# A change to a kernel

A Trainium2 kernel in raw Bass. Each change is traced through the code before it is run; then its result is given, and at the end why.

## The inputs

From the reference program:

~~~python
D_MODEL = 2048
BATCH = 1
SEQ = 256
DEPTH = 1
DEC_BATCH = 8
DEC_SEQ = 4
PAST_LEN = 256
PAGE_SIZE = 128
GDN_HEADS = 8
GDN_DK = 128
GDN_DV = 128
GDN_CONV = 4
GDN_CHUNK = 64
GDN_QK_W = GDN_HEADS * GDN_DK
GDN_V_W = GDN_HEADS * GDN_DV
DSA_HEADS = 8
DSA_KV_HEADS = 2
DSA_HEAD_DIM = 128
IDX_HEADS = 8
IDX_DIM = 64
IDX_SCALE = IDX_HEADS ** -0.5 * IDX_DIM ** -0.5
DSA_TOPK = 256
Q_BLOCK = 128
ROPE_THETA = 500000.0
ROPE_FRACTION = 4
D_FF = 5632
FFN_CONV = 3
NORM_EPS = 1e-6
kernel_name = "hybrid_gdn_dsa_convffn_decode_step"
~~~

The reference program's inputs, by name, type and shape:

~~~text
x_prompt: float32 [1, 256, 2048]
x_sample: float32 [8, 4, 2048]
c_prompt: float32 [1, 2048]
c_sample: float32 [8, 2048]
cache_k: float32 [1, 20, 128, 2, 128]
cache_v: float32 [1, 20, 128, 2, 128]
cache_idx_k: float32 [1, 20, 128, 64]
page_table: int32 [8, 2]
state_gdn: float32 [1, 8, 8, 128, 128]
state_gdn_conv: float32 [1, 8, 3, 3072]
state_ffn_conv: float32 [1, 8, 2, 11264]
w_ada: float32 [1, 2048, 12288]
b_ada: float32 [1, 12288]
g_norm1: float32 [1, 2048]
w_in: float32 [1, 2048, 10328]
w_gdn_conv: float32 [1, 4, 3072]
a_log: float32 [1, 8]
dt_bias: float32 [1, 8]
g_gdn_norm: float32 [1, 128]
w_gdn_out: float32 [1, 1024, 2048]
w_dsa_out: float32 [1, 1024, 2048]
w_o: float32 [1, 2048, 2048]
g_norm2: float32 [1, 2048]
w_up: float32 [1, 2048, 11264]
w_ffn_conv: float32 [1, 3, 11264]
b_ffn_conv: float32 [1, 11264]
w_down: float32 [1, 5632, 2048]
g_final: float32 [2048]
~~~

## The kernel

This version passes the check below. Parts that the changes do not touch are left out, as marked.

~~~python
from contextlib import ExitStack
import numpy as np
import concourse.bass as bass
from concourse import mybir
P = 128
D_MODEL, SEQ, DB, TS = 2048, 256, 8, 4
PAGE, PAST, NPOOL = 128, 256, 20
H, DK, CONV = 8, 128, 4
QH, KV, HD = 8, 2, 128
IH, ID = 8, 64
D_FF, FCONV = 5632, 3
ROPE_THETA, EPS = 500000.0, 1e-6
NS = DB * TS
N = SEQ + NS
NC = 1 + DB
NCP = NC + NC % 2
KT = D_MODEL // P
KS, CT = 4, 2
# ... lines 19 to 21 left out
QKV_T, Z_T, DSA_T = 3 * H, H, 16
FT = D_FF // P
FC = 4
NCH = FT // FC
LV = 7
L_S = PAST + TS
# ... lines 28 to 35 left out
V_GF = V_G2 + KT
V_WC = V_GF + KT
V_WF = V_WC + CONV * QKV_T
V_BF = V_WF + FCONV * 2 * FT
V_GN = V_BF + 2 * FT
V_ALL = V_GN + 1
# ... lines 42 to 51 left out
def constants():
# ... lines 53 to 76 left out
    for n, d in enumerate((HD, ID)):
# ... lines 78 to 81 left out
        cos, sin = np.cos(ang).astype(f), np.sin(ang).astype(f)
# ... lines 83 to 96 left out
    sel = np.zeros((P, H), f)
# ... lines 98 to 107 left out
def decoder_step(nc, A, O):
    f32, f32r, i32 = mybir.dt.float32, mybir.dt.float32r, mybir.dt.int32
    ALU, ACT, AX = mybir.AluOpType, mybir.ActivationFunctionType, mybir.AxisListType
    ds = bass.ds
    ctx = ExitStack()
    with ctx:
# ... lines 114 to 117 left out
            def take(self, name, shape, dt=f32):
                size = 4 * int(np.prod(shape[1:]))
                t = nc.alloc_sbuf_tensor_at(name, shape, dt, offset=self.at)
                self.at += (size + 31) // 32 * 32
                return t
        fixed = Place(base0)
        consts = fixed.take("consts", [P, sum(CONST_SIZE.values())])
        cv, off = {}, 0
        for name, size in CONST_SIZE.items():
            cv[name] = consts[:, off:off + size]
            off += size
        ident, ones = cv["ident"], cv["ones"]
        lev = cv["lev"].rearrange("p (l i) -> p l i", l=LV)
        smask = cv["smask"].rearrange("p (m i) -> p m i", m=4)
        maskb = cv["maskb"].rearrange("p (b i) -> p b i", b=DB)
        rope = cv["rope"].rearrange("p (m n) -> p m n", m=4)
        rotm = cv["rotm"].rearrange("p (m n) -> p m n", m=2)
        causal = cv["causal"].rearrange("p (c k) -> p c k", c=2)
        causal_s, sel, eps_c, one_c = cv["causal_s"], cv["sel"], cv["eps"], cv["one"]
        vec = fixed.take("vec", [P, V_ALL])
# ... lines 138 to 162 left out
        qkv = pl.take("qkv", [P, QKV_T, N])
# ... lines 164 to 169 left out
        rows = pl.take("rows", [H, 4, N])
# ... lines 171 to 181 left out
        sq = np_.take("sq", [P, 2, N])
        ht = np_.take("ht", [P, 2, N])
        hf = np_.take("hf", [P, 2, N])
        amul = np_.take("amul", [P, KT, NC])
        c_f = np_.take("c_f", [P, KT, NCP])
# ... lines 187 to 210 stand in the diff
        r_s = gq.take("r_s", [NS, P])
        u_p = gq.take("u_p", [P, P])
        u_s = gq.take("u_s", [NS, P])
        kend = gq.take("kend", [P, 2, P])
        kend_s = gq.take("kend_s", [NS, P])
        kmask = gq.take("kmask", [NS, DB, P])
        qdec = gq.take("qdec", [P, P])
        st_p = gq.take("st_p", [P, P])
        st_in = gp.take("st_in", [P, DB, P])
        st_out = gq.take("st_out", [P, DB, P])
        o_add = gq.take("o_add", [P, NS])
        o_b = gq.take("o_b", [P, N])
        assert gp.at <= rest_at
# ... lines 224 to 281 left out
        for q_ in (pl, gq, dt_, mp, fp):
            assert q_.at <= nc.sbuf_usable_end, (q_.at, nc.sbuf_usable_end)
        bank = [ctx.enter_context(nc.psum_tensor(f"bank{i}", [P, 512], f32)) for i in range(8)]
# ... lines 285 to 295 left out
        c_ready = sem("c_ready")
        sq_ready, sq_used, ssq_ready, rs_ready = sem("sq_ready"), sem("sq_used"), sem("ssq_ready"), sem("rs_ready")
        h_t, h_hi_ready, h_lo_ready = sem("h_t"), sem("h_hi_ready"), sem("h_lo_ready")
        conv_y, conv_used = sem("conv_y"), sem("conv_used")
# ... lines 300 to 307 stand in the diff
        x_done = sem("x_done")
        sil_done, act_ready, down_done = sem("sil_done"), sem("act_ready"), sem("down_done")
        y_ready = sem("y_ready")
        used = [0] * 4
        gbase = {}
        for name, groups, sets in (("ada1", 2 * KT // CT, 2), ("qkv", QKV_T // CT, 2), ("z", Z_T // CT, 2),
                                   ("dsa", DSA_T // CT, 2), ("small", 1, 1), ("ada2", 4 * KT // CT, 1),
# ... lines 315 to 322 left out
        for first, end, size in ((0, BASE["ada2"], RAW), (BASE["ada2"], BASE["out"], RAW_A), (BASE["out"], NSLOTS, RAW)):
# ... lines 324 to 341 left out
        def split_at(name, j, i=0, per=0):
            s_ = BASE[name] + j
            return s_ % (RING_A if BASE["ada2"] <= s_ < BASE["out"] else RING), s_ + i * per
        LO_DVE = BASE["qkv"] // 2
        block = ctx.enter_context(nc.Block())
        @block.sync
        def _(sp):
            def load(r, use, slot):
                sp.wait_ge(raw_free[r], use + 1)
                sp.dma_start(raw[r].rearrange("p k c -> p (k c)"),
                             A["stream"][ds(slot, 1), :, :].rearrange("s p n -> (s p) n")).then_inc(raw_in[r], 16)
            for n, (first, end, size, before) in enumerate(stretches):
                peel = 0
                if n == 2:
                    for r in range(size):
                        if r == RAW_A:
                            sp.wait_ge(X["end"], QH)
# ... lines 359 to 361 left out
                with sp.Fori(peel, loops) as i:
                    for r in range(size):
                        load(r, i + before[r], i * size + (first + r))
                for r in range(end - first - loops * size):
                    load(r, before[r] + loops, first + loops * size + r)
# ... lines 367 to 374 stand in the diff
                pool.sem_inc(raw_free[r], 1)
            pool.sem_inc(ring_free, RING)
            pool.sem_inc(sq_used, 2)
            pool.sem_inc(h_lo_ready, 2)
            def lo(name, j, i=0, per=0):
# ... lines 380 to 382 left out
                nc.gpsimd.tensor_tensor(rest[r], raw[r], w_hi[q].bitcast(f32), ALU.subtract).then_inc(lo_ready, 1)
            def h_rest(base):
                with pool.Fori(0, KT // 2) as i:
                    for s_ in range(2):
                        pool.wait_ge(h_hi_ready, i * 2 + base + s_ + 1)
                        k = i * 2 + s_
                        nc.gpsimd.tensor_tensor(h_lo[:, ds(k, 1), :].rearrange("p k n -> p (k n)"), hf[:, s_, :],
                                                h_hi[:, ds(k, 1), :].rearrange("p k n -> p (k n)").bitcast(f32),
                                                ALU.subtract).then_inc(h_lo_ready, 1)
            def run(name, first, count, per):
                with pool.Fori(0, count // per) as i:
# ... lines 394 to 396 left out
            nc.gpsimd.tensor_tensor(cact[:, :, 1, :], c_f[:, :, :], cact[:, :, 0, :].bitcast(f32), ALU.subtract).then_inc(c_ready, 1)
            with pool.Fori(0, LO_DVE // 4) as i:
# ... lines 399 to 401 left out
            run("qkv", 0, 48 + 16 + 32, 8)
            for j in range(KT // KS):
                lo("small", j)
            run("ada2", 0, 128, 8)
# ... lines 406 to 409 left out
        def _(act):
            A_ = nc.scalar.activation
# ... lines 412 to 417 left out
            act.dma_start(vec[:, :], A["vec"]).then_inc(const_in, 16)
            act.dma_start(heads_v[:, :], A["heads_v"]).then_inc(const_in, 16)
            act.dma_start(ptab[:, :], A["ptab"]).then_inc(X["load"], 16)
            def hi(name, j, i=0, per=0):
                r, use = raw_at(name, j, i, per)
                q, cnt = split_at(name, j, i, per)
                act.wait_ge(raw_in[r], use * 16 + 16)
                act.wait_ge(ring_free, cnt + 1 + (RING - RING_A if name == "ada2" else 0))
                A_(w_hi[q], raw[r], ACT.Copy).then_inc(hi_ready, 1)
# ... lines 427 to 429 left out
            A_(cact[:, :, 0, :], c_f[:, :, :], ACT.Copy).then_inc(c_ready, 1)
            def norm_stats(n):
                with act.Fori(0, KT // 2) as i:
                    for s_ in range(2):
                        if n == 0:
                            for j in range(4):
                                hi("ada1", 4 * s_ + j, i, 8)
                        act.wait_ge(sq_used, i * 2 + n * KT + s_ + 1)
                        A_(sq[:, s_, :], x[:, ds(i * 2 + s_, 1), :].rearrange("p k n -> p (k n)"),
                           ACT.Square).then_inc(sq_ready, 1)
# ... lines 440 to 444 left out
                A_(rsb[:, :], rsb[:, :], ACT.Exp, scale=-0.5).then_inc(rs_ready, 1)
            def h_round(base):
                with act.Fori(0, KT // 2) as i:
                    for s_ in range(2):
                        act.wait_ge(h_t, i * 2 + base + s_ + 1)
                        A_(h_hi[:, ds(i * 2 + s_, 1), :].rearrange("p k n -> p (k n)"), hf[:, s_, :],
                           ACT.Copy).then_inc(h_hi_ready, 1)
# ... lines 452 to 457 left out
            def silu_tiles(g, i=0, per=0):
                for c in range(CT):
# ... lines 460 to 462 left out
                    A_(qkv[:, ds(t, 1), :].rearrange("p k n -> p (k n)"), cy[:, c, :],
                       ACT.Silu).then_inc(conv_used, 1)
            for j in range(LA):
                hi("qkv", j)
            with act.Fori(0, 5) as i:
                for j in range(4):
                    hi("qkv", LA + j, i, 8)
                silu_tiles(0, i, 2)
                for j in range(4):
                    hi("qkv", LA + 4 + j, i, 8)
                silu_tiles(1, i, 2)
            for j in range(4):
                hi("qkv", 40 + LA + j)
            silu_tiles(10)
            for j in range(4):
                hi("qkv", 44 + LA + j)
# ... lines 479 to 487 left out
            for g in range(4):
                for j in range(4):
                    hi("z", LA + 4 * g + j)
                z_tiles(g)
            with act.Fori(0, 3) as i:
                for j in range(8):
                    hi("dsa", LA + j, i, 8)
            for j in range(24 + LA, 32 + 4):
                hi("dsa", j)
            act.wait_ge(small_done, 1)
            A_(sm_t[:, 0, :], sm_a[:, :], ACT.Identity, bias=heads_v[:, 1:2])
            A_(sm_b[:, :], sm_b[:, :], ACT.Exp, scale=-1.0)
            A_(heads_v[:, 0:1], heads_v[:, 0:1], ACT.Exp)
# ... lines 501 to 503 left out
            A_(sm_a[:, :], sm_a[:, :], ACT.Exp, scale=-1.0)
            act.drain()
            A_(sm_a[:, :], sm_a[:, :], ACT.Ln, bias=one_c[0:H, :]).then_inc(row_act, 1)
            act.wait_ge(row_dve, 1)
            A_(rows[:, 2, :], rows[:, 0, :], ACT.Exp)
            A_(rows[:, 3, :], rows[:, 3, :], ACT.Exp, scale=-1.0).then_inc(row_act, 1)
            act.wait_ge(small_done, 1)
            act.dma_start(O["gdn_tail_s"].rearrange("p (t n) -> p t n", t=QKV_T), cst[:, :, HI_S + NS - HI_S:]).then_inc(out_done, 16)
            act.dma_start(O["gdn_tail_p"], cpt[:, :, :].rearrange("p t n -> p (t n)")).then_inc(out_done, 16)
            def g_load(h):
                act.dma_start(st_in[:, :, :].rearrange("p b n -> p (b n)"),
# ... lines 515 to 536 stand in the diff
                        A_(x_s[:, :], bank[4][0:NS, 2 * P:2 * P + NS], ACT.Copy)
                    A_(x_p[:, :, :].rearrange("p c n -> p (c n)"), bank[4][:, 0:2 * P], ACT.Copy).then_inc(G["xs"], 1)
                    hi("ada2", l, h, 8)
                for c in range(2):
                    act.wait_ge(G["rt"], h * 2 + c + 1)
                    if c == 0:
                        A_(r_s[:, :], bank[6][0:NS, P:2 * P], ACT.Copy)
                    A_(r_p[:, :], bank[6][:, 0:P], ACT.Copy).then_inc(G["rs"], 1)
                    act.wait_ge(G["u"], h * 2 + c + 1)
                    if c == 0:
                        A_(u_s[:, :], bank[6][0:NS, P:2 * P], ACT.Copy)
                    A_(u_p[:, :], bank[6][:, 0:P], ACT.Copy).then_inc(G["us"], 1)
                hi("ada2", 7, h, 8)
                act.wait_ge(G["o"], h + 1)
                act.dma_start(O["state_p"][ds(h, 1), :, :].rearrange("h p n -> (h p) n"), st_p[:, :]).then_inc(G["spout"], 16)
                act.dma_start(O["state_s"][ds(h, 1), :, :].rearrange("h p n -> (h p) n"),
# ... lines 553 to 564 stand in the diff
                for b in range(DB):
                    for g in range(PAST // PAGE):
                        pid = act.value_load(ptab[0:1, 2 * b + g:2 * b + g + 1], min_val=0, max_val=NPOOL - 1)
                        act.dma_start(kt_c[:, b, :, PAGE * g:PAGE * (g + 1)],
                                      A["ck"][ds(pid, 1), :, :].rearrange("s p (k n) -> (s p) k n", k=KV)).then_inc(X["load"], 16)
                        act.dma_start(ik_c[:, b, PAGE * g:PAGE * (g + 1)],
                                      A["cik"][ds(pid, 1), :, :].rearrange("s p n -> (s p) n")).then_inc(X["load"], 16)
                        act.dma_start(v_c[:, b, g, :],
                                      A["cv"][ds(pid, 1), :, :].rearrange("s p n -> (s p) n")).then_inc(X["load"], 16)
# ... lines 574 to 579 left out
            A_(vtok[:, :, :].rearrange("p c n -> p (c n)"), bank[4][:, :], ACT.Copy)
            A_(vtok_s[0:NS, :], bank[5][0:NS, 0:KV * HD], ACT.Copy)
            A_(iw_t[:, :, :].rearrange("p c n -> p (c n)"), bank[6][:, 0:2 * IH], ACT.Copy, scale=IDX_SCALE)
            A_(iw_s[:, :], bank[6][0:NS, 2 * IH:3 * IH], ACT.Copy, scale=IDX_SCALE).then_inc(X["vtd"], 1)
# ... lines 584 to 593 left out
            with act.Fori(0, QH) as h:
                hi("ada2", 8 * H, h, 8)
                hi("ada2", 8 * H + 1, h, 8)
                act.wait_ge(X["m"], h + 1)
                A_(s_p[:, 0:P], s_p[:, 0:P], ACT.Exp, bias=stat[:, 0, 0:1], scale=sc_, accum_out=stat[:, 1, 0:1])
                A_(s_p[:, P:], s_p[:, P:], ACT.Exp, bias=stat[:, 0, 1:2], scale=sc_, accum_out=stat[:, 1, 1:2])
                A_(s_s[:, :], s_s[:, :], ACT.Exp, bias=stat[0:NS, 0, 2:3], scale=sc_,
                   accum_out=stat[0:NS, 1, 2:3]).then_inc(X["p"], 1)
                hi("ada2", 8 * H + 2, h, 8)
                hi("ada2", 8 * H + 3, h, 8)
                act.wait_ge(X["pt"], h + 1)
                A_(p_t[:, :, :].rearrange("p c n -> p (c n)"), bank[5][:, 0:3 * P], ACT.Copy).then_inc(X["pts"], 1)
                for j in range(4, 8):
                    hi("ada2", 8 * H + j, h, 8)
            def gate_tiles(which, i, g0):
# ... lines 609 to 611 left out
                for c in range(CT):
                    last = A_(sg[:, which, c, :], bank[2 * bs + c][:, 0:N], ACT.Sigmoid)
                last.then_inc(g_sig, 1)
# ... lines 615 to 618 left out
            for j in range(LA):
                hi("out", j)
            def out_body(i, hold=0):
                for g0 in range(2):
                    for j in range(4):
                        hi("out", LA + 12 * g0 + j, i, 24)
                    gate_tiles(0, i, g0)
                    for j in range(4, 8):
                        hi("out", LA + 12 * g0 + j, i, 24)
# ... lines 628 to 644 left out
            def ffn_silu(c0, i):
                for c in range(CT):
                    t = i * FC + c0 + c
                    act.wait_ge(conv_y, QKV_T + i * FC + c0 + c + 1)
                    A_(fsil[:, c, :], fy[:, c, :], ACT.Silu,
                       bias=vec[:, ds(t + V_BF, 1)]).then_inc(sil_done, 1)
# ... lines 651 to 676 left out
        def _(dve):
            V = nc.vector
            T_, S_, STT, CP = V.tensor_tensor, V.tensor_scalar, V.scalar_tensor_tensor, V.tensor_copy
            row = lambda a: a.rearrange("p k n -> p (k n)")
# ... lines 681 to 683 left out
            def cond_bias(name, g, sets, i=0, per=0):
# ... lines 685 to 687 left out
                T_(ada[:, ds(t, CT), :], bank[2 * (g % sets) + 1][:, 0:CT * NCP].rearrange("p (c n) -> p c n", c=CT)[:, :, 0:NC],
                   vec[:, ds(t + V_BADA, CT)].unsqueeze(2).to_broadcast([P, CT, NC]), ALU.add).then_inc(grp_free[g % sets], 1)
# ... lines 690 to 692 left out
            def ada1_pair(first, i=0):
                for g in (first, first + 1):
                    for j in (4 * g + 1, 4 * g + 3):
# ... lines 696 to 698 left out
                        T_(rest[r], raw[r], w_hi[q].bitcast(f32), ALU.subtract).then_inc(lo_dve, 1)
# ... lines 700 to 709 left out
            def scale_shift(n, sub):
# ... lines 711 to 715 left out
                with dve.Fori(0, KT // 2) as i:
# ... lines 717 to 728 left out
                    for s_ in range(2):
                        k = i * 2 + s_
                        sh = row(ada[:, ds(k + 3 * sub * KT, 1), :])
                        T_(hf[:, s_, SEQ:].rearrange("p (t b) -> p t b", b=DB), ht[:, s_, SEQ:].rearrange("p (t b) -> p t b", b=DB),
                           sh[:, 1:NC].unsqueeze(1).to_broadcast([P, TS, DB]), ALU.add).then_inc(h_t, 1)
# ... lines 734 to 738 left out
            def conv(psum, c, src, y, st, tile, tap0, taps, hist, ntile, keep):
# ... lines 740 to 742 left out
                for w_ in range(taps):
                    wc = vec[:, ds(tile + (tap0 + w_ * ntile), 1)]
                    sp_ = src[:, c, w_:w_ + SEQ]
                    ss_ = row(st[:, ds(tile, 1), DB * w_:DB * w_ + NS])
                    if w_ == 0:
                        S_(y[:, c, 0:SEQ], sp_, wc, None, ALU.mult)
                        S_(y[:, c, SEQ:], ss_, wc, None, ALU.mult)
                        CP(row(keep[:, ds(tile, 1), :]), src[:, c, SEQ:SEQ + taps - 1])
                    else:
                        STT(y[:, c, 0:SEQ], sp_, wc, y[:, c, 0:SEQ], ALU.mult, ALU.add)
                        last = STT(y[:, c, SEQ:], ss_, wc, y[:, c, SEQ:], ALU.mult, ALU.add)
                    if w_ < taps - 1:
                        dve.drain()
                return last
            with dve.Fori(0, 6) as i:
                for g in range(2):
                    bs, _ = grp("qkv", 2, g)
                    wait_group(dve, "qkv", g, i, 2)
# ... lines 761 to 766 left out
            with dve.Fori(0, 4) as i:
                for g in range(2):
                    bs, _ = grp("dsa", 2, g)
                    wait_group(dve, "dsa", g, i, 2)
                    for c in range(CT):
                        last = CP(row(dsa[:, ds(i * 4 + 2 * g + c, 1), :]), bank[2 * bs + c][:, 0:N])
# ... lines 773 to 784 left out
            STT(sm_t[:, 1, :], sm_t[:, 0, :], 0.0, sm_a[:, :], ALU.max, ALU.add)
            S_(sm_b[:, :], sm_b[:, :], 1.0, None, ALU.add)
            dve.drain()
            V.memset(sm_t[:, 0, :], 1.0)
            S_(sm_t[:, 1, :], sm_t[:, 1, :], heads_v[:, 0:1], -1.0, ALU.mult, ALU.mult)
            V.reciprocal(rows[:, 1, :], sm_b[:, :])
            dve.drain()
            for c in range(2):
                V.tensor_tensor_scan(rows[:, 0, c * P:(c + 1) * P], sm_t[:, 0, 0:P], sm_t[:, 1, c * P:(c + 1) * P], 0.0,
                                     ALU.mult, ALU.add)
            CP(rows[:, 0, SEQ:SEQ + DB], sm_t[:, 1, SEQ:SEQ + DB])
            for t in range(1, TS):
                dve.drain()
                o_ = SEQ + t * DB
                T_(rows[:, 0, o_:o_ + DB], rows[:, 0, o_ - DB:o_], sm_t[:, 1, o_:o_ + DB], ALU.add)
            dve.drain()
            for c in range(2):
                S_(rows[:, 3, c * P:(c + 1) * P], rows[:, 0, c * P:(c + 1) * P], rows[:, 0, (c + 1) * P - 1:(c + 1) * P], None, ALU.subtract)
            T_(rows[:, 3, SEQ:].rearrange("p (t b) -> p t b", b=DB), rows[:, 0, SEQ:].rearrange("p (t b) -> p t b", b=DB),
               rows[:, 0, N - DB:N].unsqueeze(1).to_broadcast([H, TS, DB]), ALU.subtract).then_inc(row_dve, 1)
            dve.wait_ge(row_tr, 1)
            for t_, bk in ((gc_t, 2), (ke_t, 3)):
# ... lines 807 to 854 stand in the diff
                dve.drain()
                T_(tt[:, 0:2, :], at_p[:, :, :], lev[:, 0, :].unsqueeze(1).to_broadcast([P, 2, P]), ALU.mult)
                T_(tt_s[:, 0, :], at_s[:, :], smask[0:NS, 1, :], ALU.mult)
                dve.drain()
                T_(tt[:, 0:2, :], ident.unsqueeze(1).to_broadcast([P, 2, P]), tt[:, 0:2, :], ALU.subtract)
# ... lines 860 to 867 stand in the diff
                CP(tt_s[:, 1, :], bank[3][0:NS, 2 * P:2 * P + NS])
# ... lines 869 to 874 stand in the diff
                    w_ = 4 if l < LV - 1 else 2
# ... lines 876 to 890 stand in the diff
                T_(r_t[:, :], v_h[:, P:2 * P], r_t[:, :], ALU.subtract)
                dve.drain()
                T_(r_t[:, :], r_t[:, :], br[:, 1, P:2 * P], ALU.mult)
# ... lines 894 to 921 stand in the diff
                T_(rot_t[:, :], bank[2 + n % 2][:, 0:N], rope[:, 2 * kind + 1, :], ALU.mult)
                T_(t_, t_, rope[:, 2 * kind, :], ALU.mult)
                dve.drain()
                T_(t_, t_, rot_t[:, :], ALU.add)
                dve.drain()
                dve.sem_inc(X["rotd"], 1)
            dve.wait_ge(G["sin"], 16 * (H + 1))
            V.memset(vtok_s[:, :], 0.0)
            V.memset(pn_t[:, :], 0.0)
            for m in range(4):
                T_(iqm[:, m, :, :], dsa[:, 12 + m, SEQ:].unsqueeze(1).to_broadcast([P, DB, NS]), maskb, ALU.mult)
# ... lines 933 to 939 left out
            for n in range(3 * IH):
# ... lines 941 to 946 left out
                if h_ == 0:
                    S_(out_, in_, w_, None, ALU.mult)
                else:
                    STT(out_, in_, w_, out_, ALU.mult, ALU.add)
# ... lines 951 to 974 left out
            S_(sc_p[:, :, :], causal, 0.0, None, ALU.is_gt)
            S_(sc_s[:, :], causal_s[0:NS, :], 0.0, None, ALU.is_gt)
# ... lines 977 to 980 left out
            S_(bias_p[:, 0:P], wk_p[:, 0, 0:P], BIG, -BIG, ALU.mult, ALU.add)
            S_(bias_p[:, P:], wk_p[:, 1, :], BIG, -BIG, ALU.mult, ALU.add)
            S_(bias_s[:, :], wk_s[:, :], BIG, -BIG, ALU.mult, ALU.add)
            dve.drain()
            with dve.Fori(0, QH) as h:
                q_h = row(dsa[:, ds(h, 1), :])
# ... lines 987 to 1025 left out
                dve.sem_inc(X["on"], 1)
# ... lines 1027 to 1128 left out
            with dve.Fori(0, KT // 2) as i:
                for s_ in range(2):
                    k = i * 2 + s_
                    xt = row(x[:, ds(k, 1), :])
                    last = STT(xt, xt, vec[:, ds(k + V_GF, 1)], rsb[:, :], ALU.mult, ALU.mult)
# ... lines 1134 to 1136 left out
        def _(pe):
            MM = nc.tensor.matmul
            row = lambda a: a.rearrange("p k n -> p (k n)")
# ... lines 1140 to 1149 left out
            def cond(name, g, sets, s_, i=0, per=0):
                j = 4 * g + s_
                if s_ == 0:
                    n0 = g + (2 * KT // CT if name == "ada2" else 0)
                    pe.wait_ge(cond_cp, i * per + (n0 + 3 - sets))
                r, _ = raw_at(name, j, i, 4 * per)
                q, n = split_at(name, j, i, 4 * per)
                out = bank[2 * (g % sets)]
                pe.wait_ge(hi_ready, n + 1)
                for k in range(KS):
                    MM(out[0:2 * NCP, 0:CT * P], cact[:, s_ * KS + k, :, :].rearrange("p m n -> p (m n)"), w_hi[q][:, k, :],
                       start=(s_ == 0 and k == 0), stop=False)
                wait_rest(name, j, i, 4 * per)
                for k in range(KS):
                    last = MM(out[0:NCP, 0:CT * P], cact[:, s_ * KS + k, 0, :], rest[r][:, k, :],
                              start=False, stop=(s_ * KS + k == KT - 1))
                    if k == 0:
                        last.then_inc(ring_free, 1)
                last.then_inc(raw_free[r], 1)
            def turn(name, g, sets, i=0, per=0):
# ... lines 1170 to 1173 left out
                for c in range(CT):
                    last = MM(bank[2 * bs + 1][:, c * NCP:(c + 1) * NCP], cond_t[:, c * P:(c + 1) * P],
                              cv["fold"][0:2 * NCP, :], start=True, stop=True)
                last.then_inc(cond_done, 1)
            def slot(name, j, hi_of, lo_of, banks, first, last_, i=0, per=0):
# ... lines 1179 to 1181 left out
                for k in range(KS):
                    for c in range(CT):
                        w_ = w_hi[q][:, k, c * P:(c + 1) * P]
                        MM(banks[c][:, 0:N], w_, hi_of(k), start=(first and k == 0), stop=False)
                        ins = MM(banks[c][:, 0:N], w_, lo_of(k), start=False, stop=False)
                wait_rest(name, j, i, per)
                for k in range(KS):
                    for c in range(CT):
                        ins = MM(banks[c][:, 0:N], rest[r][:, k, c * P:(c + 1) * P], hi_of(k),
                                 start=False, stop=(last_ and k == KS - 1))
                        if k == 0 and c == 0:
                            ins.then_inc(ring_free, 1)
                ins.then_inc(raw_free[r], 1)
# ... lines 1195 to 1202 left out
            def norm_part(n, s_, i=0):
                pe.wait_ge(sq_ready, 2 * i + (n * KT + s_ + 1))
                MM(bank[7][:, 0:N], ones, sq[:, s_ % 2, :], start=(s_ == 0), stop=(s_ == KT - 1)).then_inc(sq_used, 1)
# ... lines 1206 to 1212 left out
            def ada1_pair(first, i=0):
                for g in (first, first + 1):
                    for s_ in range(KT // KS):
                        cond("ada1", g, 2, s_, i, 2)
# ... lines 1217 to 1220 left out
            with pe.Fori(0, KT // CT - 2) as i:
# ... lines 1222 to 1227 left out
            with pe.Fori(0, 6) as i:
                for g in range(2):
                    group("qkv", 2, g, 4 * g, 4, hh, hl, i, 2, 8)
            with pe.Fori(0, 2) as i:
                for g in range(2):
                    group("z", 2, g, 4 * g, 4, hh, hl, i, 2, 8)
            with pe.Fori(0, 4) as i:
                for g in range(2):
                    group("dsa", 2, g, 4 * g, 4, hh, hl, i, 2, 8)
            group("small", 1, 0, 0, 4, hh, hl)
            pe.wait_ge(row_act, 2)
            for m, bk in ((0, 2), (3, 3)):
                for c in range(3):
# ... lines 1241 to 1256 stand in the diff
                       qk[:, :, c * P:(c + 1) * P], start=True, stop=True)
                MM(bank[3][0:NS, 0:2 * NS].rearrange("p (m n) -> p m n", m=2), qk[:, 1, SEQ:], qk[:, :, SEQ:],
                   start=True, stop=True).then_inc(G["gram"], 1)
                for c in range(2):
                    tr(bank[7][:, c * P:(c + 1) * P], qk[:, 1, c * P:(c + 1) * P], P)
                tr(bank[7][0:NS, 2 * P:3 * P], qk[:, 1, SEQ:], P).then_inc(G["kt"], 1)
                pe.wait_ge(G["sin"], h * 16 + 16)
                pe.wait_ge(G["br"], h + 1)
                for b in range(DB):
                    v2 = lambda a: a.rearrange("p m (t b) -> p m t b", b=DB)[:, :, :, b]
                    ins = MM(v2(bank[6][:, 0:2 * NS].rearrange("p (m n) -> p m n", m=2)), st_in[:, b, :], v2(qk[:, :, SEQ:]),
                             start=True, stop=True)
                ins.then_inc(G["kss"], 1)
                pe.wait_ge(G["t1"], h + 1)
# ... lines 1271 to 1283 stand in the diff
                        turn("ada2", 0, 1, h, 2)
# ... lines 1285 to 1326 stand in the diff
                    pe.wait_ge(X["rotd"], n - 1)
                MM(bank[2 + n % 2][:, 0:N], rotm[:, kind, :], t_, start=True, stop=True).then_inc(X["rot"], 1)
            for c in range(2):
                for m in range(KV):
                    tr(bank[4][:, (c * KV + m) * P:(c * KV + m + 1) * P], dsa[:, QH + KV + m, c * P:(c + 1) * P], P)
            for m in range(KV):
                tr(bank[5][0:NS, m * P:(m + 1) * P], dsa[:, QH + KV + m, SEQ:], P)
            for c in range(3):
                w_ = P if c < 2 else NS
                ins = tr(bank[6][0:w_, c * IH:(c + 1) * IH], sm_iw[:, c * P:c * P + w_], IH)
            ins.then_inc(X["vt"], 1)
            pe.wait_ge(X["rotd"], len(turned))
            for n in range(3 * IH):
# ... lines 1340 to 1343 left out
                if n < 2 * IH:
                    c = n // IH
                    ins = MM(bank[2 + n % 2][:, 0:SEQ], dsa[pr, 12 + h_ // 2, c * P:(c + 1) * P], ikk[pr, 0:SEQ], start=True, stop=True)
                else:
                    if n == 2 * IH:
                        pe.wait_ge(X["newk"], 1)
                    for b in range(DB):
                        ins = MM(bank[2 + n % 2][0:NS, 0:L_S], iqm[pr, h_ // 2, b, :], ik_c[pr, b, :], start=(b == 0), stop=(b == DB - 1))
                ins.then_inc(X["idx"], 1)
            pe.wait_ge(X["rel"], 3 * IH)
            with pe.Fori(0, QH) as h:
                def fill(n):
                    cond("ada2", 2 * H + n // 4, 1, n % 4, h, 2)
                kv = (h >> 2).with_bounds(min_val=0, max_val=KV - 1)
                MM(bank[2][:, 0:N], rotm[:, 0, :], row(dsa[:, ds(h, 1), :]), start=True, stop=True).then_inc(X["rotq"], 1)
                pe.wait_ge(X["q"], h + 1)
                kt_h = row(dsa[:, ds(kv + QH, 1), :])
                MM(bank[3][:, 0:P], q_r[:, 0:P], kt_h[:, 0:P], start=True, stop=True)
                MM(bank[3][:, P:P + SEQ], q_r[:, P:2 * P], kt_h[:, 0:SEQ], start=True, stop=True)
                for b in range(DB):
                    ins = MM(bank[4][0:NS, 0:L_S], q_m[:, b, :], row(kt_c[:, b, ds(kv, 1), :]), start=(b == 0), stop=(b == DB - 1))
                ins.then_inc(X["s"], 1)
                fill(0)
                fill(1)
# ... lines 1368 to 1375 left out
                fill(2)
# ... lines 1377 to 1386 left out
                fill(3)
                pe.wait_ge(X["on"], h + 1)
# ... lines 1389 to 1442 left out
def kernel(**inputs):
    import concourse.bacc as bacc
    from concourse.bass_utils import run_bass_kernel_spmd
    I = {k: np.asarray(v) for k, v in inputs.items()}
# ... lines 1447 to 1507 left out
    def split(a):
        return a[:SEQ], a[SEQ:].reshape(TS, DB, -1).transpose(1, 0, 2)
# ... lines 1510 to 1513 left out
    kp, ks = split(tokens(o["k"], KV))
# ... lines 1515 to 1526 left out
~~~

## The check

Each version is built for the chip and then run in the instruction-level simulator with its race detector on. The run must end, and the outputs must be finite and agree with the reference within bounds. A version can fail by a data race, a semaphore race, a deadlock, NaN or inf, wrong values, a read of memory that it has not written, or a refusal by the build. The simulator fills memory that was never written with NaN and refuses most reads of bytes that still belong to an earlier tile.

## Change 1, to the kernel above

~~~diff
--- before.py
+++ after.py
@@ -187,24 +187,24 @@
         gp = Place(ring_at)
         gc_t = gp.take("gc_t", [P, 3, H])
         ke_t = gp.take("ke_t", [P, 3, H])
-        sqb = gp.take("sqb", [P, 2, N])
-        nrm = gp.take("nrm", [P, 2, N])
+        sqb = gp.take("sqb", [P, 3, N])
+        nrm = gp.take("nrm", [P, 3, N])
         qk = gp.take("qk", [P, 2, N])
         rows_m = gp.take("rows_m", [H, 3, N])
         br = gp.take("br", [P, 3, N])
-        e_p = gp.take("e_p", [P, 2, P])
         e_s = gp.take("e_s", [NS, NS])
-        qkd_p = gp.take("qkd_p", [P, 2, P])
         qkd_s = gp.take("qkd_s", [NS, NS])
         at_s = gp.take("at_s", [NS, NS])
         bt_s = gp.take("bt_s", [NS, NS])
         tt = gp.take("tt", [P, 4, P])
         tt_s = gp.take("tt_s", [NS, 2, NS])
-        x_p = gp.take("x_p", [P, 2, P])
         x_s = gp.take("x_s", [NS, NS])
         gq = Place(tail_at)
         at_p = gq.take("at_p", [P, 2, P])
-        bt_p = gq.take("bt_p", [P, LV - 1, 2, P])
+        e_p = gq.take("e_p", [P, 2, P])
+        qkd_p = gq.take("qkd_p", [P, 2, P])
+        x_p = gq.take("x_p", [P, 2, P])
+        bt_p = gq.take("bt_p", [P, 2, 2, P])
         r_t = gq.take("r_t", [P, P])
         r_ts = gq.take("r_ts", [P, NS])
         r_p = gq.take("r_p", [P, P])
@@ -300,8 +300,8 @@
         small_done = sem("small_done")
         row_dve, row_act, row_tr = sem("row_dve"), sem("row_act"), sem("row_tr")
         G = {n: sem("gdn_" + n) for n in (
-            "sq ssq rowm bc nrm br qk gram kt e d t1 t1t x xs dt t kss ra rt rs u us kend qkd sa S1 ks rb sb o osq "
-            "oss on sin spout ssout dve act").split()}
+            "sq ssq rowm bc nrm br qk gram kt e d t1 t1t x xs dt t kss ra rt rs u us kend qkd sa S1 ks ssm rb sb o "
+            "sin spout ssout dve").split()}
         X = {n: sem("dsa_" + n) for n in (
             "load rot rotd vt vtd iqm idx rel acc newk topk q rotq s m p pn pt ptm pts o on ot end outd ikn").split()}
         g_sig, mix_done = sem("g_sig"), sem("mix_done")
@@ -367,8 +367,8 @@
             sp.wait_ge(y_ready, KT // 2)
             sp.dma_start(O["y"], x[:, :, :].rearrange("p k n -> p (k n)")).then_inc(out_done, 16)
             sp.wait_ge(out_done, 16 * 8)
-            sp.wait_ge(G["spout"], 16 * H)
-            sp.wait_ge(G["ssout"], 16 * H)
+            sp.wait_ge(G["spout"], 16 * (H + 1))
+            sp.wait_ge(G["ssout"], 16 * (H + 1))
         @block.gpsimd
         def _(pool):
             for r in range(RAW):
@@ -515,22 +515,28 @@
                               A["state"][ds(h, 1), :, :].rearrange("h p n -> (h p) n")).then_inc(G["sin"], 16)
             g_load(0)
             act.wait_ge(out_done, 32)
-            with act.Fori(0, H) as h:
-                A_(sqb[:, 0, :], qkv[:, ds(h, 1), :].rearrange("p k n -> p (k n)"), ACT.Square)
-                A_(sqb[:, 1, :], qkv[:, ds(h + H, 1), :].rearrange("p k n -> p (k n)"), ACT.Square).then_inc(G["sq"], 1)
-                hi("ada2", 0, h, 8)
-                act.wait_ge(G["ssq"], h + 1)
+            def squares(hr):
+                A_(sqb[:, 0, :], qkv[:, ds(hr, 1), :].rearrange("p k n -> p (k n)"), ACT.Square)
+                A_(sqb[:, 1, :], qkv[:, ds(hr + H, 1), :].rearrange("p k n -> p (k n)"), ACT.Square).then_inc(G["sq"], 1)
+            def norms(n, m):
+                act.wait_ge(G["ssq"], n)
                 A_(nrm[:, 0, :], bank[2][:, 0:N], ACT.Ln, bias=eps_c)
                 A_(nrm[:, 1, :], bank[3][:, 0:N], ACT.Ln, bias=eps_c)
+                if m == 3:
+                    A_(nrm[:, 2, :], bank[7][:, 0:N], ACT.Ln, bias=eps_c, scale=1.0 / DK)
                 act.drain()
-                A_(nrm[:, :, :], nrm[:, :, :], ACT.Exp, scale=-0.5).then_inc(G["nrm"], 1)
-                act.wait_ge(G["bc"], h + 1)
-                for m in range(3):
-                    last = A_(br[:, m, :], bank[4 + m][:, 0:N], ACT.Copy)
+                A_(nrm[:, 0:m, :], nrm[:, 0:m, :], ACT.Exp, scale=-0.5).then_inc(G["nrm"], 1)
+                act.wait_ge(G["bc"], n)
+                for c in range(3):
+                    last = A_(br[:, c, :], bank[4 + c][:, 0:N], ACT.Copy)
                 last.then_inc(G["br"], 1)
+            squares(0)
+            norms(1, 2)
+            with act.Fori(0, H) as h:
                 act.wait_ge(G["e"], h + 1)
                 A_(e_s[:, :], e_s[:, :], ACT.Exp)
                 A_(e_p[:, :, :], e_p[:, :, :], ACT.Exp).then_inc(G["d"], 1)
+                hi("ada2", 0, h, 8)
                 for l in range(1, LV):
                     act.wait_ge(G["x"], h * (LV - 1) + l)
                     if l == 1:
@@ -553,12 +559,11 @@
                               st_out[:, :, :].rearrange("p b n -> p (b n)")).then_inc(G["ssout"], 16)
                 hn = (h + 1) & (H - 1)
                 g_load(hn)
-                A_(sqb[:, 0, :], o_b[:, :], ACT.Square).then_inc(G["osq"], 1)
-                act.wait_ge(G["oss"], h + 1)
-                A_(nrm[:, 0, :], bank[7][:, 0:N], ACT.Ln, bias=eps_c, scale=1.0 / DK)
-                act.drain()
-                A_(nrm[:, 0, :], nrm[:, 0, :], ACT.Exp, scale=-0.5).then_inc(G["on"], 1)
-                act.wait_ge(G["dve"], h + 1)
+                A_(sqb[:, 2, :], o_b[:, :], ACT.Square)
+                squares(hn)
+                norms(h + 2, 3)
+            act.wait_ge(G["dve"], 1)
+            act.wait_ge(G["br"], H + 1)
             act.wait_ge(G["sin"], 16 * (H + 1))
             with ExitStack() as rs_:
                 act.wait_ge(X["load"], 16)
@@ -807,48 +812,36 @@
                 CP(t_[:, 0:2, :].rearrange("p c h -> p (c h)"), bank[bk][:, 0:2 * H])
                 CP(t_[0:NS, 2, :], bank[bk][0:NS, 2 * H:3 * H])
             dve.drain()
+            def head_rows(hr):
+                S_(rows_m[:, :, :], rows[:, 0:3, :], sel[0:H, ds(hr, 1)], None, ALU.mult).then_inc(G["rowm"], 1)
+            def head_qk(hr, n):
+                dve.wait_ge(G["nrm"], n)
+                STT(qk[:, 0, :], row(qkv[:, ds(hr, 1), :]), DK ** -0.5, nrm[:, 0, :], ALU.mult, ALU.mult)
+                T_(qk[:, 1, :], row(qkv[:, ds(hr + H, 1), :]), nrm[:, 1, :], ALU.mult).then_inc(G["qk"], 1)
+            dve.sem_inc(G["spout"], 16)
+            dve.sem_inc(G["ssout"], 16)
+            head_rows(0)
+            head_qk(0, 1)
             with dve.Fori(0, H) as h:
-                q_h, k_h, v_h = (row(qkv[:, ds(h + m * H, 1), :]) for m in range(3))
-                S_(rows_m[:, :, :], rows[:, 0:3, :], sel[0:H, ds(h, 1)], None, ALU.mult).then_inc(G["rowm"], 1)
-                dve.wait_ge(G["nrm"], h + 1)
-                STT(qk[:, 0, :], q_h, DK ** -0.5, nrm[:, 0, :], ALU.mult, ALU.mult)
-                T_(qk[:, 1, :], k_h, nrm[:, 1, :], ALU.mult).then_inc(G["qk"], 1)
+                v_h = row(qkv[:, ds(h + 2 * H, 1), :])
+                def level_mask(l):
+                    T_(bt_p[:, l % 2, :, :], at_p[:, :, :], lev[:, l, :].unsqueeze(1).to_broadcast([P, 2, P]), ALU.mult)
                 dve.wait_ge(G["br"], h + 1)
                 for c in range(2):
                     S_(e_p[:, c, :], br[:, 0, c * P:(c + 1) * P], gc_t[:, c, ds(h, 1)], 0.0, ALU.subtract, ALU.min)
                 S_(e_s[:, :], br[0:NS, 0, SEQ:], gc_t[0:NS, 2, ds(h, 1)], 0.0, ALU.subtract, ALU.min)
-                T_(r_t[:, :], v_h[:, 0:P], br[:, 1, 0:P], ALU.mult)
                 dve.drain()
                 dve.sem_inc(G["e"], 1)
-                T_(qdec[:, :], qk[:, 0, P:2 * P], br[:, 2, P:2 * P], ALU.mult)
-                dve.wait_ge(G["kss"], h + 1)
-                T_(o_add[:, :], bank[6][:, 0:NS], br[:, 2, SEQ:], ALU.mult)
-                T_(r_ts[:, :], bank[6][:, NS:2 * NS], br[:, 2, SEQ:], ALU.mult)
-                dve.drain()
-                T_(r_ts[:, :], v_h[:, SEQ:], r_ts[:, :], ALU.subtract)
-                dve.drain()
-                T_(r_ts[:, :], r_ts[:, :], br[:, 1, SEQ:], ALU.mult)
-                dve.drain()
-                dve.sem_inc(G["ra"], 1)
-                dve.wait_ge(G["kt"], h + 1)
-                for c in range(2):
-                    S_(kend[:, c, :], bank[7][:, c * P:(c + 1) * P], ke_t[:, c, ds(h, 1)], None, ALU.mult)
-                S_(kend_s[:, :], bank[7][0:NS, 2 * P:3 * P], ke_t[0:NS, 2, ds(h, 1)], None, ALU.mult)
-                dve.drain()
-                T_(kmask[:, :, :], kend_s[:, :].unsqueeze(1).to_broadcast([NS, DB, P]),
-                   cv["bcol"][0:NS, :].unsqueeze(2).to_broadcast([NS, DB, P]), ALU.mult)
-                dve.drain()
-                dve.sem_inc(G["kend"], 1)
                 dve.wait_ge(G["d"], h + 1)
                 T_(e_p[:, :, :], e_p[:, :, :], cv["incl"].unsqueeze(1).to_broadcast([P, 2, P]), ALU.mult)
                 T_(e_s[:, :], e_s[:, :], smask[0:NS, 0, :], ALU.mult)
                 dve.drain()
                 dve.wait_ge(G["gram"], h + 1)
                 g_p = bank[2][:, :].rearrange("p (c m n) -> p c m n", c=2, m=2)
+                T_(at_p[:, :, :], g_p[:, :, 1, :], e_p[:, :, :], ALU.mult)
+                T_(at_s[:, :], bank[3][0:NS, NS:2 * NS], e_s[:, :], ALU.mult)
                 T_(qkd_p[:, :, :], g_p[:, :, 0, :], e_p[:, :, :], ALU.mult)
-                T_(at_p[:, :, :], g_p[:, :, 1, :], e_p[:, :, :], ALU.mult)
                 T_(qkd_s[:, :], bank[3][0:NS, 0:NS], e_s[:, :], ALU.mult)
-                T_(at_s[:, :], bank[3][0:NS, NS:2 * NS], e_s[:, :], ALU.mult)
                 dve.drain()
                 T_(at_p[:, :, :], at_p[:, :, :], br[:, 1, 0:SEQ].rearrange("p (c n) -> p c n", c=2), ALU.mult)
                 T_(at_s[:, :], at_s[:, :], br[0:NS, 1, SEQ:], ALU.mult)
@@ -860,8 +853,7 @@
                 T_(tt_s[:, 0, :], ident[0:NS, 0:NS], tt_s[:, 0, :], ALU.subtract)
                 dve.drain()
                 dve.sem_inc(G["t1"], 1)
-                for c in range(2):
-                    T_(bt_p[:, :, c, :], at_p[:, c, :].unsqueeze(1).to_broadcast([P, LV - 1, P]), lev[:, 1:LV, :], ALU.mult)
+                level_mask(1)
                 T_(bt_s[:, :], at_s[:, :], smask[0:NS, 2, :], ALU.mult)
                 dve.wait_ge(G["t1t"], h + 1)
                 CP(tt[:, 2:4, :].rearrange("p c n -> p (c n)"), bank[3][:, 0:2 * P])
@@ -869,6 +861,29 @@
                 dve.drain()
                 dve.sem_inc(G["t"], 1)
                 for l in range(1, LV):
+                    if l < LV - 1:
+                        level_mask(l + 1)
+                    if l == 1:
+                        dve.wait_ge(G["kss"], h + 1)
+                        T_(o_add[:, :], bank[6][:, 0:NS], br[:, 2, SEQ:], ALU.mult)
+                        T_(r_ts[:, :], bank[6][:, NS:2 * NS], br[:, 2, SEQ:], ALU.mult)
+                        T_(r_t[:, :], v_h[:, 0:P], br[:, 1, 0:P], ALU.mult)
+                        dve.drain()
+                        T_(r_ts[:, :], v_h[:, SEQ:], r_ts[:, :], ALU.subtract)
+                    if l == 2:
+                        T_(r_ts[:, :], r_ts[:, :], br[:, 1, SEQ:], ALU.mult)
+                        T_(qdec[:, :], qk[:, 0, P:2 * P], br[:, 2, P:2 * P], ALU.mult)
+                        dve.wait_ge(G["kt"], h + 1)
+                        for c in range(2):
+                            S_(kend[:, c, :], bank[7][:, c * P:(c + 1) * P], ke_t[:, c, ds(h, 1)], None, ALU.mult)
+                        S_(kend_s[:, :], bank[7][0:NS, 2 * P:3 * P], ke_t[0:NS, 2, ds(h, 1)], None, ALU.mult)
+                    if l == 3:
+                        T_(kmask[:, :, :], kend_s[:, :].unsqueeze(1).to_broadcast([NS, DB, P]),
+                           cv["bcol"][0:NS, :].unsqueeze(2).to_broadcast([NS, DB, P]), ALU.mult)
+                    if l == 4:
+                        dve.sem_inc(G["kend"], 1)
+                        dve.wait_ge(G["ssout"], h * 16 + 16)
+                        T_(st_out[:, :, :], st_in[:, :, :], br[:, 2, N - DB:N].unsqueeze(2).to_broadcast([P, DB, P]), ALU.mult)
                     if l == 5:
                         cond_copy("ada2", 0, 1, h, 2)
                     dve.wait_ge(G["dt"], h * (LV - 1) + l)
@@ -876,15 +891,15 @@
                     tv = tt[:, 0:w_, :].rearrange("p c n -> p (c n)")
                     T_(tv, tv, bank[5][:, 0:w_ * P], ALU.subtract)
                     if l == 1:
-                        T_(tt_s[:, 0, :], tt_s[:, 0, :], bank[6][0:NS, 0:NS], ALU.subtract)
+                        T_(tt_s[:, 0, :], tt_s[:, 0, :], bank[3][0:NS, 0:NS], ALU.subtract)
                     dve.drain()
                     dve.sem_inc(G["t"], 1)
                 cond_bias("ada2", 0, 1, h, 2)
+                dve.wait_ge(G["spout"], h * 16 + 16)
                 dve.wait_ge(G["sa"], h + 1)
                 CP(st_p[:, :], bank[3][:, 0:P])
                 dve.drain()
                 dve.sem_inc(G["S1"], 1)
-                T_(st_out[:, :, :], st_in[:, :, :], br[:, 2, N - DB:N].unsqueeze(2).to_broadcast([P, DB, P]), ALU.mult)
                 dve.wait_ge(G["ks"], h + 1)
                 T_(r_t[:, :], bank[4][:, 0:P], br[:, 2, P:2 * P], ALU.mult)
                 dve.drain()
@@ -894,28 +909,32 @@
                 dve.drain()
                 dve.sem_inc(G["rb"], 1)
                 for m, bk in enumerate((5, 7)):
+                    dve.wait_ge(G["ssm"], h * 2 + m + 1)
                     so = st_out[:, 4 * m:4 * m + 4, :].rearrange("p b n -> p (b n)")
                     T_(so, so, bank[bk][:, :], ALU.add)
                 dve.wait_ge(G["sb"], h + 1)
-                STT(st_p[:, :], st_p[:, :], br[:, 2, SEQ - 1:SEQ], bank[3][:, 0:P], ALU.mult, ALU.add)
                 CP(o_b[:, 0:SEQ], bank[2][:, 0:SEQ])
                 T_(o_b[:, SEQ:], bank[2][:, SEQ:N], o_add[:, :], ALU.add)
+                STT(st_p[:, :], st_p[:, :], br[:, 2, SEQ - 1:SEQ], bank[3][:, 0:P], ALU.mult, ALU.add)
                 dve.drain()
                 dve.sem_inc(G["o"], 1)
+                hn = (h + 1) & (H - 1)
+                head_rows(hn)
                 cond_copy("ada2", 1, 1, h, 2)
-                dve.wait_ge(G["on"], h + 1)
-                STT(o_b[:, :], o_b[:, :], vec[:, V_GN:V_GN + 1], nrm[:, 0, :], ALU.mult, ALU.mult)
+                head_qk(hn, h + 2)
+                STT(o_b[:, :], o_b[:, :], vec[:, V_GN:V_GN + 1], nrm[:, 2, :], ALU.mult, ALU.mult)
                 dve.drain()
                 T_(o_b[:, :], o_b[:, :], row(z[:, ds(h, 1), :]), ALU.mult)
                 dve.drain()
                 CP(row(og_hi[:, ds(h, 1), :]), o_b[:, :])
                 dve.drain()
                 T_(row(og_lo[:, ds(h, 1), :]), o_b[:, :], row(og_hi[:, ds(h, 1), :]).bitcast(f32), ALU.subtract)
-                dve.drain()
                 cond_bias("ada2", 1, 1, h, 2)
-                dve.wait_ge(G["spout"], h * 16 + 16)
-                dve.wait_ge(G["ssout"], h * 16 + 16)
-                dve.sem_inc(G["dve"], 1)
+            dve.drain()
+            dve.wait_ge(G["spout"], H * 16 + 16)
+            dve.wait_ge(G["ssout"], H * 16 + 16)
+            dve.wait_ge(G["br"], H + 1)
+            dve.sem_inc(G["dve"], 1)
             turned = [(dsa[:, QH + m, :], 0) for m in range(KV)] + [(dsa[:, 12 + m, :], 1) for m in range(4)] + [(ikk[:, :], 1)]
             for n, (t_, kind) in enumerate(turned):
                 dve.wait_ge(X["rot"], n + 1)
@@ -1241,16 +1260,20 @@
                     w_ = P if c < 2 else NS
                     ins = tr(bank[bk][0:w_, c * H:(c + 1) * H], rows[:, m, c * P:c * P + w_], H)
             ins.then_inc(row_tr, 1)
-            with pe.Fori(0, H) as h:
-                def fill(n):
-                    cond("ada2", n // 4, 1, n % 4, h, 2)
-                pe.wait_ge(G["rowm"], h + 1)
-                pe.wait_ge(G["sq"], h + 1)
+            def head_sums(n, last_o):
+                pe.wait_ge(G["rowm"], n)
+                pe.wait_ge(G["sq"], n)
+                if last_o:
+                    MM(bank[7][:, 0:N], ones, sqb[:, 2, :], start=True, stop=True)
                 MM(bank[2][:, 0:N], ones, sqb[:, 0, :], start=True, stop=True)
                 MM(bank[3][:, 0:N], ones, sqb[:, 1, :], start=True, stop=True).then_inc(G["ssq"], 1)
                 for m in range(3):
                     ins = MM(bank[4 + m][:, 0:N], ones[0:H, :], rows_m[:, m, :], start=True, stop=True)
                 ins.then_inc(G["bc"], 1)
+            head_sums(1, False)
+            with pe.Fori(0, H) as h:
+                def fill(n):
+                    cond("ada2", n // 4, 1, n % 4, h, 2)
                 pe.wait_ge(G["qk"], h + 1)
                 for c in range(2):
                     MM(bank[2][:, c * 2 * P:(c + 1) * 2 * P].rearrange("p (m n) -> p m n", m=2), qk[:, 1, c * P:(c + 1) * P],
@@ -1271,13 +1294,12 @@
                 for c in range(2):
                     tr(bank[3][:, c * P:(c + 1) * P], tt[:, c, :], P)
                 tr(bank[3][0:NS, 2 * P:2 * P + NS], tt_s[:, 0, :], NS).then_inc(G["t1t"], 1)
-                pe.wait_ge(G["ra"], h + 1)
                 for l in range(1, LV):
                     pe.wait_ge(G["t"], h * LV + l)
                     for c in range(2):
                         if l == 1 and c == 1:
                             MM(bank[4][0:NS, 2 * P:2 * P + NS], bt_s[:, :], tt_s[:, 1, :], start=True, stop=True)
-                        ins = MM(bank[4][:, c * P:(c + 1) * P], bt_p[:, l - 1, c, :], tt[:, 2 + c, :], start=True, stop=True)
+                        ins = MM(bank[4][:, c * P:(c + 1) * P], bt_p[:, l % 2, c, :], tt[:, 2 + c, :], start=True, stop=True)
                     ins.then_inc(G["x"], 1)
                     fill(l - 1)
                     if l == LV - 1:
@@ -1285,42 +1307,45 @@
                     pe.wait_ge(G["xs"], h * (LV - 1) + l)
                     for c in range(2):
                         if l == 1 and c == 1:
-                            MM(bank[6][0:NS, 0:NS], x_s[:, :], tt_s[:, 0, :], start=True, stop=True)
+                            MM(bank[3][0:NS, 0:NS], x_s[:, :], tt_s[:, 0, :], start=True, stop=True)
                         ins = MM(bank[5][:, c * P:(c + 1) * P], x_p[:, c, :], tt[:, c, :], start=True, stop=True)
                     if l < LV - 1:
                         for c in range(2):
                             ins = MM(bank[5][:, (2 + c) * P:(3 + c) * P], tt[:, c, :], x_p[:, c, :], start=True, stop=True)
                     ins.then_inc(G["dt"], 1)
                 pe.wait_ge(G["t"], h * LV + LV)
+                pe.wait_ge(G["kend"], h + 1)
                 tr(bank[6][0:NS, P:2 * P], r_ts[:, :], P)
                 tr(bank[6][:, 0:P], r_t[:, :], P).then_inc(G["rt"], 1)
                 pe.wait_ge(G["rs"], h * 2 + 1)
                 MM(bank[6][:, 0:P], tt[:, 0, :], r_p[:, :], start=True, stop=True)
                 MM(bank[6][0:NS, P:2 * P], tt_s[:, 0, :], r_s[:, :], start=True, stop=True).then_inc(G["u"], 1)
-                pe.wait_ge(G["kend"], h + 1)
                 pe.wait_ge(G["us"], h * 2 + 1)
-                MM(bank[3][:, 0:P], kend[:, 0, :], u_p[:, :], start=True, stop=True)
+                MM(bank[3][:, 0:P], kend[:, 0, :], u_p[:, :], start=True, stop=True).then_inc(G["sa"], 1)
                 MM(bank[2][:, 0:P], u_p[:, :], qkd_p[:, 0, :], start=True, stop=True)
                 MM(bank[2][:, SEQ:N], u_s[:, :], qkd_s[:, :], start=True, stop=True)
-                for b in range(DB):
-                    ins = MM(bank[5 if b < 4 else 7][:, (b % 4) * P:(b % 4 + 1) * P], kmask[:, b, :], u_s[:, :], start=True, stop=True)
-                ins.then_inc(G["sa"], 1)
                 fill(6)
                 pe.wait_ge(G["S1"], h + 1)
                 MM(bank[4][:, 0:P], st_p[:, :], qk[:, 1, P:2 * P], start=True, stop=True).then_inc(G["ks"], 1)
+                def sample_states(m):
+                    for b in range(4):
+                        ins = MM(bank[(5, 7)[m]][:, b * P:(b + 1) * P], kmask[:, 4 * m + b, :], u_s[:, :], start=True, stop=True)
+                    ins.then_inc(G["ssm"], 1)
+                sample_states(0)
                 pe.wait_ge(G["rb"], h + 1)
                 tr(bank[6][:, 0:P], r_t[:, :], P).then_inc(G["rt"], 1)
+                sample_states(1)
                 pe.wait_ge(G["rs"], h * 2 + 2)
                 MM(bank[6][:, 0:P], tt[:, 1, :], r_p[:, :], start=True, stop=True).then_inc(G["u"], 1)
+                MM(bank[2][:, P:2 * P], st_p[:, :], qdec[:, :], start=True, stop=False)
                 pe.wait_ge(G["us"], h * 2 + 2)
-                MM(bank[2][:, P:2 * P], st_p[:, :], qdec[:, :], start=True, stop=False)
-                MM(bank[2][:, P:2 * P], u_p[:, :], qkd_p[:, 1, :], start=False, stop=True)
-                MM(bank[3][:, 0:P], kend[:, 1, :], u_p[:, :], start=True, stop=True).then_inc(G["sb"], 1)
+                MM(bank[3][:, 0:P], kend[:, 1, :], u_p[:, :], start=True, stop=True)
+                MM(bank[2][:, P:2 * P], u_p[:, :], qkd_p[:, 1, :], start=False, stop=True).then_inc(G["sb"], 1)
                 fill(7)
-                pe.wait_ge(G["osq"], h + 1)
-                MM(bank[7][:, 0:N], ones, sqb[:, 0, :], start=True, stop=True).then_inc(G["oss"], 1)
+                head_sums(h + 2, True)
                 turn("ada2", 1, 1, h, 2)
-                pe.wait_ge(G["dve"], h + 1)
+            pe.wait_ge(G["dve"], 1)
+            pe.wait_ge(G["br"], H + 1)
             turned = [(dsa[:, QH + m, :], 0) for m in range(KV)] + [(dsa[:, 12 + m, :], 1) for m in range(4)] + [(ikk[:, :], 1)]
             for n, (t_, kind) in enumerate(turned):
                 if n >= 2:
~~~

### Trace

1. The hunks, in order.
 - Allocation: `sqb`, `nrm` grow to 3 rows in `gp`; `e_p`, `qkd_p`, `x_p` move from `gp` to `gq`; `bt_p` shrinks from 6 levels to 2.
 - Semaphores: `osq`, `oss`, `on`, `act` go; `ssm` appears.
 - SP: final `spout`/`ssout` waits become 16*(H+1).
 - ACT: `squares`, `norms`; next head's squares, norm and `br` move to the tail of the trip.
 - DVE: `head_rows`, `head_qk` move to the tail; mask levels are double buffered; kss, kend, kmask and st_out work move into the level loop; `ssm` waits are added; per-trip `spout`/`ssout`/`dve` waits change.
 - PE: `head_sums` moves to the tail; level 1's small product goes to bank 3; sample states are split in two; the loop-end `dve` wait goes.

2. Space. `gp` changes by 2*288*4 = +2304 bytes and loses 3*1024 = 3072, so it shrinks. `gq` gains 3072 and loses 4 levels * 1024 = 4096, so it shrinks too. Both asserts hold if they held before.

3. Removed names. `G["on"]`, `G["osq"]`, `G["oss"]` have no printed use left; `X["on"]` is separate. `G["act"]` has no printed use in either version.

4. Prologue. ACT `squares(0)` sets sq=1. DVE `head_rows(0)` sets rowm=1. PE `head_sums(1, False)` gives ssq=1, bc=1. ACT `norms(1,2)` writes nrm rows 0 and 1, nrm=1, then br=1. DVE `head_qk(0,1)` gives qk=1. PE writes banks 2 and 3 in trip 0 after qk>=1, and nrm=1 follows ACT's bank reads. Banks 2 and 3 were read by DVE for `gc_t`/`ke_t`; does PE's ssq product overwrite them early? It waits rowm>=1, incremented by DVE after those copies and a `dve.drain()`. Closed.

5. Trip tail, head h. DVE: `o` = h+1, then `head_rows(hn)` gives rowm=h+2. ACT after `o`: output DMAs, `g_load(hn)`, square of o_b into row 2, `squares(hn)` with sq=h+2. PE `head_sums(h+2)` waits both. The semaphore on the last square covers the earlier o_b square, as ScalarE is strict FIFO and increments at completion. Last trip: hn=0, counts reach H+1, matching all final waits. Counts balance.

6. Does `head_rows(hn)` overwrite `rows_m` while PE reads it? The previous reads ended by bc=h+1; ACT waits bc and increments br; DVE waited `br >= h+1`. Ordered. `sqb` rows 0,1: rewritten by ACT after its own wait on ssq=h+1. Row 2: read before the ssq increment on later matmuls, which complete in order.

7. `br` is rewritten at the tail by ACT after bc=h+2. DVE's last reads of br are the `st_p` STT and `o_add` additions, before the drain and `o`. ACT waited `o`. Does DVE read br after `o`? `head_qk` uses nrm, o_b uses nrm row 2. Closed.

8. `nrm` at tail of h+1: ACT rewrites all three rows after ssq=h+3, which needs rowm=h+3, issued by DVE after the end of trip h. The row-2 read by STT precedes a drain in trip h. For rows 0,1, `head_qk` is earlier still. Ordered.

9. `o_b`: ACT reads it for row 2 before sq; DVE overwrites it with STT after nrm=h+2, which follows. DVE's CP to `o_b` next trip comes after many drains. `qk` overwrite at tail: PE's last qk read is `ks` (qk[:,1,P:2P]), waited by DVE. DVE's qdec read is its own, and drained. `gram`, `kt` and `kss` readers are waited. Closed.

10. PSUM banks at the tail. `head_sums(h+2)` writes banks 7, 2, 3, 4, 5, 6. Bank 7: DVE's sample read before `o`. Bank 2: o_b copies before `o`. Bank 3: STT before `o`. Bank 4: DVE's r_t read before rb. Bank 5: sample m=0 before `o`. Bank 6: ACT's u_p copy precedes `o` since sb required us. rowm is after the drain following these. `cond` uses banks 0 and 1 with one set. Fine.

11. Next trip PE writes bank 2 (gram) after qk=h+2, hence nrm. Bank 3 gram likewise. Bank 7 (`tr` of kt): ACT's Ln read of bank 7 precedes nrm. Bank 6 (`kss`): needs ACT's copy of bank 6 done; PE waits `G["br"], h + 1` before it. Bank 4: level 1 needs `t`, after DVE's br wait. Bank 5: same. Good.

12. Level-1 small product now in bank 3. PE writes bank[3][0:32, 0:32] after xs. Bank 3 then held the `t1t` transposes; DVE copied them before `t`, and PE waited t=1. Is bank 3 touched by another engine at the time? DVE reads it after dt=1, and dt increments on a later matmul; in order. Next PE write to bank 3 is `sa`, after t=LV. Fine. Bank 6 meanwhile is read by DVE (kss) in l=1, not written by PE until `rt`, which follows t=LV and kend.

13. Bank 7: DVE reads kend at l=2; the next write is sample_states(1), after rb. Bank 5: sample_states(0) is issued after S1; DVE's last bank 5 read is level 6, drained before t. Bank 7's sample and DVE's read use ssm=2h+2; bank 5's ssm=2h+1. Could sample_states write bank 5 while DVE reads bank 5? The read waits ssm. Closed.

14. Double-buffered masks. `level_mask(l+1)` writes slot (l+1)%2 at the start of level l. That slot was last read by PE for level l-1, proven by dt(l-1), which follows x(l-1). For l=1: slot 0 was last read in level 6 of the previous trip, passed by dt. `level_mask(1)` writes slot 1, last read at level 5. For l=2 PE reads slot 0: written before the drain and t at level 1's end. Level 1's slot: drain before t. Closed.

15. at_p, e_p, qkd_p lifetimes. `qkd_p` is read by PE until sb, and DVE writes it next trip after sb. `e_p` is written by DVE at the trip start; ACT's Exp of the prior trip ended by `d`. `kend` at l=2: PE's previous reads of kend are `sa` and the one before `sb`; both complete. `kmask` prior reads: ssm. `r_ts`: read by PE before rt; DVE rewrites next trip. `qdec` at l=2: PE's read precedes sb.

16. DVE intra-engine dependencies. r_ts: T_ at l=1, drain, subtract, then the level-1 drain before the l=2 multiply. At l=2 kend_s then level drain then kmask at l=3; level drain; `kend` at l=4. o_add drained. `r_t` and `r_ts` final writes drain before t at levels 1 and 2; PE needs t=LV. Tail: `head_qk` writes qk, then the next trip's reads by qdec are later. `at_p` multiply drained as printed. o_b STT after copies: drained. The removed drain after `og_lo` guards nothing read by DVE; the later `dve.drain()` precedes `dve` inc.

17. `st_out` at l=4. DVE waits ssout >= 16h+16; the prologue adds 16, so at h it means h DMAs complete. Read of st_in: at h, is `sin` guarded? DVE waits kss>=h+1, and PE had waited sin=16h+16 before it. But `sin` arrival seen through PE orders DVE. `g_load(hn)` overwrites st_in after `o`; DVE's read precedes. PE's read precedes kss. Good. `st_p`: spout >= 16h+16 before CP likewise.

18. Semaphore race: a DVE `sem_inc` of 16 and DMA increments share spout. Could the wait value be met by different increments? The inc of 16 is executed before DVE's head loop. ACT issues the first spout DMA only after o=1, far later on DVE. One DMA is in flight at a time: the next one follows o=h+2, after DVE's wait on 16(h+2)... the trip h+1 wait is 16(h+2), covering DMA h. Ordered. Can SP's wait for 16*(H+1) be ambiguous? It is the total; all increments are needed. `sin`: g_load(hn) after the previous finished. Final wait `16*(H+1)` covers H+1 loads.

19. `sem_inc` on DVE is a sequencer instruction, not completion. Those on data in the loop follow a drain: `e`, `t1`, `t`, `S1`, `rb`, `o`. `kend` inc at l=4 follows the level-3 drain. Rows: `head_rows` attaches its own increment; one instruction. `head_qk`: the increment on the second op covers the first by FIFO and completion order, as in the passing code.

20. ACT deadlock check with `hi`. ACT's order in trip: e, d, `hi(0)`, then levels with x, xs, `hi(l)`, …, `hi(7)`, `o`. PE consumes fill(0) after x(1), fill(5) at level 6, fill(6) after sa, fill(7) after sb. `hi(0)` previously preceded the ssq wait; now it follows `d`. Its ring_free wait needs earlier cond slots, which PE finishes: fill(7) of h-1 comes before `head_sums(h+1)`, so it is done. cond_copy/turn: `turn("ada2",1)` comes after `head_sums`; DVE's `cond_copy(1)` waits on the group of fill(7), and is before `head_qk`. PE's `head_sums` needs rowm (earlier) and sq (ACT after `o`). No cycle. `turn` needs cond_cp, given before `head_qk`. cond_bias needs turn. At l=5, `cond_copy(0)` needs fill(3), issued at level 4; turn(0) comes in the left-out line near `l == LV - 1`. Unchanged.

21. kend cycle: PE waits kend after t=LV; DVE increments at l=4 before. ssout wait at l=4 depends on ACT's DMA of h-1, issued after `o`. No cycle. `ra` has no waiter left, and no increment. Final: ACT waits dve=1, DVE waits br=H+1, ACT gave it earlier. PE waits both.

22. Post-loop overlap: KV DMAs on ACT into possibly overlapping memory wait dve=1, whose increment follows a drain, spout, ssout and br. PE's reads of sqb/rows_m precede bc, hence br. PE's last turn reads cond_t; cond_bias waited on it. Closed.

23. Forecast: no fault is met. The riskiest new access is the tail `br` and bank reuse by the next head's sums while the current head finishes; `dve.sem_inc(G["o"], 1)` after the drain, followed by `head_rows`' increment, closes it. Unseen lines carry the remaining risk.

Verdict before the run: it passes the check (chance of passing: 83 in 100).

### Result

The version passed the check.

## Why change 1 passed

A near version failed with a data race:

~~~text
RaceCondition: Single-core race (core 0)
WRITE(v_c_120) without proper synchronization with prior op WRITE(br_92) which is Activation instruction #544, but this WRITE is only synchronized with Activation instructions through #543. The current op is SDMA packets on HWDGE queue of Activation (qActDynamicHW) engines 0,1,2,3,4,5,6,7,8,9,10,11,12,13,14,15 (#72 on engine 0).
Prior Instruction I-1279 : ACT Activation wait:S[gdn_bc]>=R[Activation_tmp_1270] out=[dt.float32@br_92_set:[[864, 128], [1, 288]]] in=[dt.float32@bank4_set:[[512, 128], [1, 288]], 0, 1, 0] func=ActivationFunctionType.Copy 
[cut]
~~~

From that version to this one:

~~~diff
--- before.py
+++ after.py
@@ -564,4 +564,5 @@
                 norms(h + 2, 3)
             act.wait_ge(G["dve"], 1)
+            act.wait_ge(G["br"], H + 1)
             act.wait_ge(G["sin"], 16 * (H + 1))
             with ExitStack() as rs_:
@@ -933,4 +934,5 @@
             dve.wait_ge(G["spout"], H * 16 + 16)
             dve.wait_ge(G["ssout"], H * 16 + 16)
+            dve.wait_ge(G["br"], H + 1)
             dve.sem_inc(G["dve"], 1)
             turned = [(dsa[:, QH + m, :], 0) for m in range(KV)] + [(dsa[:, 12 + m, :], 1) for m in range(4)] + [(ikk[:, :], 1)]
~~~

The easiest place to break is the loop exit. In the last trip `hn` is 0, and `norms(h + 2, 3)` still writes `br`, although no later head uses it. Before the change, `br` was written and consumed inside each trip, and `act.wait_ge(G["dve"], h + 1)` closed the trip.

Now DVE's last handshake with ACT inside the loop is `nrm`, through `head_qk(hn, h + 2)`. The three `br` copies come after the `nrm` increment, so `dve` alone proves only the Exp. The near version lacked `act.wait_ge(G["br"], H + 1)` and DVE's wait of the same value. There the message pairs the `br_92` copy from bank 4 (#544) with an ACT-queue DMA writing `v_c_120`. That DMA is ordered only through #543, likely the Exp.

The rule that decides the case comes from the message: ACT's program order does not order its own compute before its DMA. This agrees with the Trainium skill's PSUM page, where the sequencer waits for dispatch, not completion.

`br` counts one in the prologue and H in the loop, and its increment sits on the last copy. `H + 1` therefore proves all three copies complete, through the engine's in-order stream. ACT's wait protects its own DMAs. DVE's wait puts the same fact behind `dve`. PE's wait stood in both versions.

The trace in hindsight. The forecast was right. Steps 21 and 22 decided it: the post-loop DMAs wait for `dve`, "whose increment follows a drain, spout, ssout and br". They do not say that `br` trails `nrm`, and step 23 ranks the loop tail as riskier than this exit.

Step 7 is false in "DVE's last reads of br are the `st_p` STT and `o_add` additions". The late addition reads bank 2 and `o_add`. `br` entered `o_add` at l == 1, so the last read is the STT alone.

Step 20 is false in "turn(0) comes in the left-out line": `turn("ada2", 0, 1, h, 2)` is printed.

Step 20's cycle check also rests on the left-out bodies of `cond_copy` and `turn`. Step 19 closes `head_qk` partly on the passing code. The pass settles these doubts for the simulator; a chip was not run.

To carry over. When work for the next trip moves to a loop's tail, list what the last trip still writes. Check that a completion wait or an explicit drain that covers the final write, not only an earlier one of the same engine, precedes any DMA that reuses those bytes, even one issued from that engine.
